# A change to a kernel

A Trainium2 kernel in raw Bass. Each change is traced through the code before it is run; then its result is given, and at the end why.

## The inputs

From the reference program:

~~~python
D_MODEL = 1024
BATCH = 1
SEQ = 512
DEPTH = 2
DEC_BATCH = 8
DEC_SEQ = 1
PAST_LEN = 1024
PAGE_SIZE = 128
F32 = jnp.float32
HEAD_DIM = 64
POOL_WINDOWS = (2, 4, 8, 16)
POOL_GROUPS = len(POOL_WINDOWS)
POOL_DIM = D_MODEL // 4
POOL_GROUP = POOL_DIM // POOL_GROUPS
POOL_BUF = max(POOL_WINDOWS) - 1
NSA_DIM = D_MODEL - POOL_DIM
NSA_HEADS = NSA_DIM // HEAD_DIM
NSA_KV_HEADS = 4
NSA_REP = NSA_HEADS // NSA_KV_HEADS
KV_DIM = NSA_KV_HEADS * HEAD_DIM
CMP_LEN = 32
CMP_STRIDE = 16
SLC_LEN = 64
SLC_TOP = 16
WINDOW = 512
QBLOCK = 128
IN_DIM_EVEN = POOL_DIM + NSA_DIM + 6 * KV_DIM + 3 * NSA_HEADS
RWKV_HEAD = 64
RWKV_HEADS = D_MODEL // RWKV_HEAD
DECAY_LORA = 64
AAA_LORA = 64
MV_LORA = 32
GATE_LORA = 128
LN_X_EPS = 64e-5
D_FF = 4 * D_MODEL
PLE_DIM = 256
RMS_EPS = 1e-6
N_EVEN = (DEPTH + 1) // 2
N_ODD = DEPTH // 2
NEG_INF = -1e30
SEL_BIG = 1e9
kernel_name = 'pool_nsa_rwkv7_hybrid_step'
~~~

The reference program's inputs, by name, type and shape:

~~~text
x_prompt: float32 [1, 512, 1024]
x_sample: float32 [8, 1, 1024]
cache_k: float32 [1, 80, 128, 2, 4, 64]
cache_v: float32 [1, 80, 128, 2, 4, 64]
page_table: int32 [8, 8]
state_win_k: float32 [1, 8, 512, 4, 64]
state_win_v: float32 [1, 8, 512, 4, 64]
state_pool: float32 [1, 8, 15, 256]
state_shift: float32 [1, 8, 1024]
state_wkv: float32 [1, 8, 16, 64, 64]
p_prompt: float32 [2, 1, 512, 256]
p_sample: float32 [2, 8, 1, 256]
norm_mix: float32 [2, 1024]
norm_mlp: float32 [2, 1024]
norm_ple: float32 [2, 1024]
mlp_w1: float32 [2, 1024, 4096]
mlp_w2: float32 [2, 4096, 1024]
ple_proj: float32 [2, 256, 1024]
ple_gate: float32 [2, 1024, 1024]
even_w_in: float32 [1, 1024, 2596]
even_w_out: float32 [1, 1024, 1024]
pool_w: float32 [1, 4, 64, 64]
pool_scale: float32 [1, 256]
q_gain: float32 [1, 64]
k_gain: float32 [1, 3, 64]
cmp_pe: float32 [1, 2, 32, 64]
cmp_w: float32 [1, 2, 32, 64, 64]
rwkv_mu: float32 [1, 6, 1024]
rwkv_wr: float32 [1, 1024, 1024]
rwkv_wk: float32 [1, 1024, 1024]
rwkv_wv: float32 [1, 1024, 1024]
rwkv_wo: float32 [1, 1024, 1024]
rwkv_w0: float32 [1, 1024]
rwkv_w1: float32 [1, 1024, 64]
rwkv_w2: float32 [1, 64, 1024]
rwkv_a0: float32 [1, 1024]
rwkv_a1: float32 [1, 1024, 64]
rwkv_a2: float32 [1, 64, 1024]
rwkv_v0: float32 [0, 1024]
rwkv_v1: float32 [0, 1024, 32]
rwkv_v2: float32 [0, 32, 1024]
rwkv_g1: float32 [1, 1024, 128]
rwkv_g2: float32 [1, 128, 1024]
rwkv_kk: float32 [1, 1024]
rwkv_ka: float32 [1, 1024]
rwkv_rk: float32 [1, 16, 64]
rwkv_lnw: float32 [1, 1024]
rwkv_lnb: float32 [1, 1024]
~~~

## The kernel

This version passes the check below. Parts that the changes do not touch are left out, as marked.

~~~python
import math
from contextlib import ExitStack
import numpy as np
import concourse.bass as bass
from concourse import mybir
F32 = mybir.dt.float32
F32R = mybir.dt.float32r
I32 = mybir.dt.int32
ALU = mybir.AluOpType
ACT = mybir.ActivationFunctionType
AX = mybir.AxisListType
D, SEQ, NS, PAST, PAGE = 1024, 512, 8, 1024, 128
T = SEQ + NS
HT = T // 2
KC = D // 128
HD, HEADS, GROUPS, REP = 64, 12, 4, 3
NQ = SEQ // 128
PAGES = PAST // PAGE
WIN = 512
CL, CS = 32, 16
NC_P = SEQ // CS - 1
# ... lines 22 to 27 stand in the diff
NCH = SEQ // CH
EPS = 1e-6
NEG = -1e30
V_MIX, V_MLP, V_PLE, V_MU = 0, 16, 32, 48
V_W0, V_A0, V_KK, V_KA, V_RK, V_LNW, V_LNB = (96 + 8 * i for i in range(7))
V_PS, V_QG, V_KG = 152, 154, 155
NV = 158
# ... lines 35 to 42 left out
def slopes():
    s = [2.0 ** (-8.0 * (i + 1) / 8) for i in range(8)]
    s += [2.0 ** (-8.0 * (i + 1) / 16) for i in range(0, 16, 2)][:4]
    return np.asarray(s, np.float32)
SLOPE = slopes()
def constants():
# ... lines 49 to 54 stand in the diff
    c["dist"] = np.where(x > 0, NEG, x).astype(np.float32)
    t = (np.arange(NQ)[None, :] * 128 + p)[:, :, None, None]
    j = np.arange(32)[None, None, None, :]
    heads = np.array([(2 * gp + g2) * REP + r for g2 in range(2) for gp in range(2) for r in range(REP)])
    dd = t - (CS * j + CL - 1)
    ok = (dd >= 0) & (j < NC_P)
    c["cmpbias"] = np.where(ok, -SLOPE[heads][None, None, :, None] * dd, NEG).astype(np.float32)
    c["cmpok"] = np.broadcast_to(ok, (128, NQ, 1, 32)).astype(np.float32).copy()
    ic = np.zeros((128, 2, SEQ), np.float32)
    for gi, w in enumerate((2, 4, 8, 16)):
        ic[(gi % 2) * 64:(gi % 2) * 64 + 64, gi // 2] = 1.0 / np.minimum(w, np.arange(SEQ) + 1)
    c["invcnt"] = ic
    row = np.arange(128)
# ... lines 68 to 70 left out
    same = (np.arange(NS)[None, :] == s[:, None])
    b = np.zeros((128, NCOL), np.float32)
    b[:, C_SLC:C_NSLC] = -sl * (PAST - np.arange(PAST))[None, :]
    dw = WIN - np.arange(WIN)
# ... lines 75 to 77 left out
    b[:, C_CMP:] = -sl * (PAST - (CS * np.arange(NC_S) + CL - 1))[None, :]
    c["sbias"] = b
    c["samegs"] = ((g[:, None] == g[None, :]) & (s[:, None] == s[None, :])).astype(np.float32)
    c["own_sample"] = (s[None, :] == np.arange(NS)[:, None]).astype(np.float32)
    c["own_head"] = ((g * REP + r)[:, None] == np.arange(HEADS)[None, :]).astype(np.float32) * live[:, None]
    c["blockno"] = np.broadcast_to(np.arange(1, 15, dtype=np.float32), (128, 14)).copy()
    ss, tt = np.arange(CH)[:, None], np.arange(CH)[None, :]
# ... lines 85 to 98 left out
def build(nc, a, o):
    with ExitStack() as top:
        sb = lambda ctx, name, shape, dt=F32: ctx.enter_context(nc.sbuf_tensor(name, shape, dt))
        sem = lambda name: top.enter_context(nc.semaphore(name))
        P = top.enter_context(nc.psum_tensor("P", [128, 8, 512], F32))
        h = sb(top, "h", [128, KC, T])
        vec = sb(top, "vec", [128, NV])
# ... lines 106 to 108 left out
        headones = sb(top, "headones", [128, 128])
        rstd = sb(top, "rstd", [128, T])
        fixed_in = sem("fixed_in")
        stage_in = sem("stage_in")
# ... lines 113 to 128 left out
        state = {"split": 0, "unit": 0, "tile": 0, "norm": 0, "stage": 0, "stores": 0, "half": 0}
# ... lines 130 to 138 left out
        halves = lambda ap: ap.rearrange("p (a b) -> p a b", a=2)
# ... lines 140 to 191 left out
        def weight_rests(pool, units, ws):
            for u in units:
                pool.wait_ge(whead_ready, u + 1)
                pool.tensor_tensor(ws[:, u % 2, 1, :], ring[:, u % RING, :], ws[:, u % 2, 0, :].bitcast(F32),
                                   ALU.subtract).then_inc(wsplit_ready, 1)
# ... lines 197 to 199 left out
        def split_head(act, src, dst):
            act.activation(dst, src, ACT.Copy).then_inc(xhead_ready, 1)
        def split_rest(dve, n, src, xh, dst):
            dve.wait_ge(xhead_ready, n + 1)
            dve.tensor_tensor(dst, src, xh.bitcast(F32), ALU.subtract).then_inc(xsplit_ready, 1)
# ... lines 205 to 207 left out
        def norm_act(act, i, dst, halves_of=None, units=None, ws=None):
            for k in range(KC):
                act.activation(dst[:, k, :], h[:, k, :], ACT.Square).then_inc(sq_ready, 1)
# ... lines 211 to 214 left out
            act.activation(rstd[:, :], rstd[:, :], ACT.Sqrt).then_inc(rstd_ready, 1)
# ... lines 216 to 226 left out
        def norm_dve(dve, step, i, dst, col, halves_of=None, n=0):
            dve.wait_ge(ssum_ready, i + 1)
            step(dve.tensor_scalar(halves(rstd[:, :]), P[:, 6:8, 0:HT], 1.0 / D, EPS, ALU.mult, ALU.add))
            dve.reciprocal(rstd[:, :], rstd[:, :]).then_inc(rvar_ready, 1)
# ... lines 231 to 239 left out
        def tail(layer, u0):
            HC = FF // 128 // 2
            with ExitStack() as ctx:
# ... lines 243 to 270 left out
                def _(sp):
                    stream_weights(sp, u0 + 16)
                    sp.wait_ge(xsplit_ready, x_1 + KC)
                    sp.dma_start(pl, a["p"][layer]).then_inc(stage_in, 16)
                    stream_weights(sp, u0 + TAIL + RING)
                @block.gpsimd
                def _(pool):
                    weight_rests(pool, range(u0, u0 + TAIL), ws)
                @block.tensor
                def _(pe):
                    norm_pe(pe, n1, full)
                    for b, (up, t_up, down, t_down) in enumerate(halves_):
                        dense(pe, t_up, up, ws, u, chunk_ready=ready(pe, x_1))
                        dense(pe, t_down, down, ws, hid, per_group=2, chunk_ready=ready(pe, x_hid[b]))
                    pe.wait_ge(tile_free, t_gate)
                    norm_pe(pe, n2, full)
                    dense(pe, t_gate, gate, ws, u, chunk_ready=ready(pe, x_2))
                    dense(pe, t_proj, proj, ws, pls, nk=2, cols=D, times=4, chunk_ready=ready(pe, x_pl))
                @block.scalar
                def _(act):
# ... lines 291 to 309 left out
                    act.wait_ge(stage_in, landed)
# ... lines 311 to 316 left out
                    for m in range(KC):
                        act.wait_ge(tile_done, t_gate + m + 1)
                        act.activation(halves(full[:, m, :]), tile(t_gate + m), ACT.Sigmoid).then_inc(tile_free, 1)
# ... lines 320 to 322 left out
                def _(dve):
                    step = Chain(dve, dve_step, "dve")
                    norm_dve(dve, step, n1, full, V_MLP + KC * layer, u, x_1)
                    for b, (up, t_up, down, t_down) in enumerate(halves_):
# ... lines 327 to 336 left out
                        for m in range(KC):
                            dve.wait_ge(tile_done, t_down + m + 1)
                            hv = halves(h[:, m, :])
                            dve.tensor_tensor(hv, hv, tile(t_down + m), ALU.add).then_inc(tile_free, 1)
# ... lines 341 to 350 left out
        def layer0():
            with ExitStack() as c0:
                xn = sb(c0, "xn0", [128, KC, T])
                Z = sb(c0, "Z", [128, 20, T])
# ... lines 355 to 359 left out
                KB = lambda b, gp: 8 + 2 * b + gp
# ... lines 361 to 369 left out
        def add_product(x, units, name):
            with ExitStack() as ctx:
# ... lines 372 to 375 left out
                with nc.Block(no_gpsimd_drain=True) as block:
                    @block.sync
                    def _(sp):
                        stream_weights(sp, units[-1] + 1 + RING)
                    @block.gpsimd
                    def _(pool):
                        weight_rests(pool, units, ws)
                    @block.tensor
                    def _(pe):
                        dense(pe, first, units, ws, xs, chunk_ready=lambda k: pe.wait_ge(xsplit_ready, x0 + k + 1))
                    @block.scalar
                    def _(act):
                        weight_head(act, units[0], units, ws)
                        for k in range(KC):
                            split_head(act, x[:, k, :], xs[0][:, k, :])
                        for u in units[1:]:
                            weight_head(act, u, units, ws)
                    @block.vector
                    def _(dve):
                        for k in range(KC):
                            split_rest(dve, x0 + k, x[:, k, :], xs[0][:, k, :], xs[1][:, k, :])
                        for m in range(KC):
                            dve.wait_ge(tile_done, first + m + 1)
                            hv = halves(h[:, m, :])
                            dve.tensor_tensor(hv, hv, tile(first + m), ALU.add).then_inc(tile_free, 1)
        def project_in(xn, Z, gates):
            with ExitStack() as ctx:
                wgl = sb(ctx, "wgl", [128, KC, 3 * HEADS])
# ... lines 404 to 421 stand in the diff
                with nc.Block(no_gpsimd_drain=True) as block:
                    @block.gpsimd
                    def _(pool):
# ... lines 425 to 431 stand in the diff
                        norm_pe(pe, i, xn)
                        dense(pe, first, units, ws, xs, chunk_ready=lambda k: pe.wait_ge(xsplit_ready, x0 + k + 1))
                        pe.wait_ge(stage_in, landed)
                        pe.wait_ge(tile_free, last)
                        for t in range(NQ + 1):
                            n = 128 if t < NQ else NS
                            for k in range(KC):
                                mm = pe.matmul(P[0:n, 0, t * 36:t * 36 + 36], xn[:, k, t * 128:t * 128 + n],
                                               wgl[:, k, :], start=k == 0, stop=k == KC - 1)
# ... lines 441 to 452 stand in the diff
                        norm_act(act, i, xn, xs, units, ws)
                        for m in range(20):
                            act.wait_ge(tile_done, first + m + 1)
                            act.activation(halves(Z[:, m, :]), tile(first + m), ACT.Copy).then_inc(tile_free, 1)
                            if m % 2:
                                weight_head(act, units[m // 2] + 2, units, ws)
                        act.wait_ge(logits_ready, 1)
                        act.activation(gates[:, 0:NQ, :], P[:, 0, 0:NQ * 36].rearrange("p (t c) -> p t c", t=NQ),
# ... lines 461 to 488 stand in the diff
                wa = sb(ctx, "wa", [128, 2, 15 + SEQ])
                wb = sb(ctx, "wb", [128, 2, 15 + SEQ])
                dev = sb(ctx, "dev", [128, 2, T])
                inv = sb(ctx, "inv", [128, 2, SEQ])
# ... lines 493 to 501 left out
                state["stage"] += 48
                landed = state["stage"]
                state["stores"] += 48
                W = (2, 4, 8, 16)
                with nc.Block(no_gpsimd_drain=True) as block:
                    @block.sync
                    def _(sp):
                        sp.dma_start(inv[:, :, :], a["invcnt"]).then_inc(stage_in, 16)
                        sp.dma_start(past[:, :, :, :], a["state_pool"]).then_inc(stage_in, 16)
                        sp.dma_start(pw[:, :, :], a["pool_w"]).then_inc(stage_in, 16)
                        sp.dma_start(o["kv"], Z[:, 8:20, :]).then_inc(stores, 16)
                        sp.dma_start(o["pool_p"], Z[:, 0:2, SEQ - 15:SEQ]).then_inc(stores, 16)
                        sp.wait_ge(rows_ready, 1)
                        sp.dma_start(o["pool_s"], newpast[:, :, :, :]).then_inc(stores, 16)
                        sp.wait_ge(stores, state["stores"])
                    @block.tensor
                    def _(pe):
# ... lines 519 to 530 left out
                        pe.wait_ge(stage_in, landed)
# ... lines 532 to 538 left out
                    def _(act):
                        for b in range(2):
                            for gp in range(2):
                                act.wait_ge(turned, 2 * b + gp + 1)
                                act.activation(Vt[:, b, :, gp * 128:(gp + 1) * 128],
                                               P[:, 2 * b + gp, :].rearrange("p (t d) -> p t d", t=NQ),
                                               ACT.Copy).then_inc(vcopied, 1)
                        act.wait_ge(turned, 5)
                        act.activation(Vn[:, :, :], P[0:NS, 4, :].rearrange("p (b d) -> p b d", b=2),
                                       ACT.Copy).then_inc(vcopied, 1)
                    @block.vector
                    def _(dve):
# ... lines 551 to 554 left out
                        dve.wait_ge(stage_in, landed)
                        dve.tensor_copy(newpast[:, :, :, 0:14], past[:, :, :, 1:15])
                        dve.tensor_copy(newpast[:, :, :, 14], Z[:, 0:2, SEQ:T]).then_inc(rows_ready, 1)
                        src = ext
                        for gi, w in enumerate(W):
                            dst = (wa, wb)[gi % 2]
# ... lines 561 to 565 left out
                            src = dst
# ... lines 567 to 573 left out
                        dve.sem_inc(dev_ready, 1)
# ... lines 575 to 579 left out
        def compress_and_score(mix, Z, KCb, VCt, VCp, KB, pages):
            with ExitStack() as ctx:
# ... lines 582 to 609 left out
                NK = (NS + 1) * 2 * NC_S
                kflat = KCb[:, :, :, :].rearrange("p s g c -> p (s g c)")
                sq = raw[0][:, 0, :, :].rearrange("p g c -> p (g c)")[:, 0:NK]
                kr = raw[0][:, 1, :, :].rearrange("p g c -> p (g c)")[:, 0:NK]
                N3 = NK // 3
                with nc.Block(no_gpsimd_drain=True) as block:
                    @block.sync
                    def _(sp):
                        sp.dma_start(pages[:, :], a["page_table"]).then_inc(pages_in, 16)
                        sp.wait_ge(pages_in, 16)
                        for s in range(NS + 1):
                            if s < NS:
# ... lines 622 to 632 left out
                                if s == 0:
                                    sp.dma_start(pe_[:, :, :], a["cmp_pe"]).then_inc(stage_in, 16)
                                    sp.dma_start(cw[:, :, :, :], a["cmp_w"]).then_inc(stage_in, 16)
# ... lines 636 to 642 left out
                    def _(pe):
                        pe.wait_ge(q_ready, 1)
                        for s in range(NS + 1):
                            if s < NS:
# ... lines 647 to 654 left out
                                if s == 0:
                                    pe.wait_ge(stage_in, landed)
# ... lines 657 to 661 left out
                            for kv in range(2):
# ... lines 663 to 665 left out
                                for l in range(CL):
                                    rows = slice(l, l + CS * (nc_ - 1) + 1, CS)
                                    src = raw[s % 2][:, kv, :, rows] if s < NS else Z[:, KB(kv, 0):KB(kv, 0) + 2, rows]
# ... lines 669 to 699 left out
                    def _(act):
                        act.wait_ge(cmp_free, 2 * NS + 2)
                        act.activation(sq, kflat, ACT.Square).then_inc(ksq_ready, 1)
                        act.wait_ge(kvar_ready, 1)
                        act.activation(kr, kr, ACT.Sqrt).then_inc(kroot_ready, 1)
                        act.wait_ge(vturned, 1)
                        for half in range(2):
                            act.activation(VCt[0:NC_S, 4 * half:4 * half + 4, :],
                                           P[0:NC_S, 4 + 2 * half:6 + 2 * half, :]
                                           .rearrange("p b (s d) -> p (b s) d", s=2),
                                           ACT.Copy).then_inc(vct_copied, 1)
                        act.wait_ge(vturned, 2)
                        act.activation(VCp[:, :], P[:, 4, 0:256], ACT.Copy).then_inc(vct_copied, 1)
                    @block.vector
                    def _(dve):
# ... lines 715 to 729 left out
                        dve.sem_inc(q_ready, 1)
                        dve.wait_ge(peb_done, 1)
                        step(dve.tensor_copy(peb[:, :], P[:, 3, 0:2]))
                        for s in range(NS + 1):
                            for kv, dst in ((0, KCb), (1, VCb)):
                                n = NC_S if s < NS else NC_P
                                dve.wait_ge(cmp_done, 2 * s + kv + 1)
                                dve.tensor_scalar(dst[:, s, :, 0:n],
                                                  P[:, 4 + 2 * kv + s % 2, 0:2 * n].rearrange("p (g c) -> p g c", g=2),
                                                  peb[:, kv:kv + 1], None, ALU.add).then_inc(cmp_free, 1)
# ... lines 740 to 742 left out
                        dve.reciprocal(kr, kr).then_inc(kvar_ready, 1)
# ... lines 744 to 746 left out
        def sample_attention(mix, gates, Vn, VCt, pages):
            with ExitStack() as ctx:
                S = sb(ctx, "S", [128, NCOL])
# ... lines 750 to 789 left out
                with nc.Block(no_gpsimd_drain=True) as block:
                    @block.sync
                    def _(sp):
                        for dst, src in ((bias[:, :], "sbias"), (samegs[:, :], "samegs"), (blockno[:, :], "blockno"),
                                         (own_sample[:, :], "own_sample"), (own_head[:, :], "own_head")):
                            sp.dma_start(dst, a[src]).then_inc(stage_in, 16)
                        for s in range(0, NS, 2):
                            load_values(sp, s)
                        for p in range(2):
                            sp.wait_ge(stored[p], 16 * NS // 2)
# ... lines 800 to 848 left out
                    def _(dve):
                        step = Chain(dve, dve_step, "dve")
                        dve.wait_ge(stage_in, landed)
                        add = lambda c, n, ps: step(dve.tensor_tensor(S[:, c:c + n], ps, bias[:, c:c + n], ALU.add))
# ... lines 853 to 860 left out
                        def scale(b, gate):
# ... lines 862 to 901 left out
        def prompt_attention(mix, Z, gates, Vt, VCp, KCb, KB):
            with ExitStack() as ctx:
# ... lines 904 to 910 left out
                S = sb(ctx, "S_", [128, SB, 2, 512])
# ... lines 912 to 934 left out
                with nc.Block(no_gpsimd_drain=True) as block:
                    @block.sync
                    def _(sp):
                        sp.dma_start(cbias[:, :, :, :], a["cmpbias"]).then_inc(stage_in, 16)
                        sp.dma_start(cok[:, :, :, :], a["cmpok"]).then_inc(stage_in, 16)
                        sp.dma_start(dist[:, :], a["dist"]).then_inc(stage_in, 16)
                        stream_weights(sp, U_OUT + RING)
# ... lines 942 to 1037 left out
                    def _(dve):
                        step = Chain(dve, dve_step, "dve")
                        dve.wait_ge(stage_in, landed)
# ... lines 1041 to 1049 left out
                        dve.tensor_tensor(rows, rows, wide(mx), ALU.subtract).then_inc(cmx_ready, 1)
# ... lines 1051 to 1098 left out
        def layer1():
            with ExitStack() as c0:
                R = sb(c0, "R", [128, KC, T])
                with ExitStack() as c1:
                    K, V = (sb(c1, n, [128, KC, T]) for n in ("K", "V"))
# ... lines 1104 to 1107 left out
                    L = sb(c1, "L", [128, KC, T])
                    A = sb(c1, "A", [128, KC, T])
                    N_ = sb(c1, "N_", [128, KC, T])
# ... lines 1111 to 1115 left out
        def mix_and_project(R, K, V, tw, ta, tg):
            with ExitStack() as ctx:
# ... lines 1118 to 1129 left out
                normed = sem("normed")
                ORDER = ((1, (lw, tw, 64, ACT.Tanh)), (4, (la, ta, 64, ACT.Copy)), (5, (lg, tg, 128, ACT.Sigmoid)),
# ... lines 1132 to 1139 left out
                with nc.Block(no_gpsimd_drain=True) as block:
                    @block.sync
                    def _(sp):
                        for dst, src in ((prev, a["state_shift"]),
                                         (V[:, 0, 0:512], a["rwkv_w1"].rearrange("p k c -> p (k c)")),
                                         (V[:, 1, 0:512], a["rwkv_a1"].rearrange("p k c -> p (k c)")),
                                         (V[:, 2:4, 0:512], a["rwkv_g1"].rearrange("p (b k) c -> p b (k c)", b=2))):
                            sp.dma_start(dst, src).then_inc(stage_in, 16)
                        stream_weights(sp, U_WO)
                        sp.wait_ge(normed, 1)
                        sp.dma_start(o["shift"], xn[:, :, SEQ - 1:T]).then_inc(stores, 16)
                        stream_weights(sp, U_WO + 1)
                        sp.wait_ge(stores, state["stores"])
                    @block.gpsimd
                    def _(pool):
                        weight_rests(pool, range(U_R, U_WO), ws)
# ... lines 1156 to 1172 left out
                    def _(act):
                        units = range(U_R, U_WO)
                        norm_act(act, i, xn, None, units, ws)
                        for j in range(3):
                            _, dst, n, f = ORDER[j][1]
                            act.wait_ge(low_used, KC * (j + 1))
                            act.activation(halves(dst[0:n, :]), P[0:n, 2 * j:2 * j + 2, 0:HT], f).then_inc(low_free, 1)
                        for j, dst in enumerate((R, K, V)):
# ... lines 1181 to 1185 left out
                            for m in range(KC):
                                act.wait_ge(tile_done, firsts[j] + m + 1)
                                act.activation(halves(dst[:, m, :]), tile(firsts[j] + m), ACT.Copy)\
# ... lines 1189 to 1192 left out
                    def _(dve):
# ... lines 1194 to 1196 left out
                        dve.wait_ge(stage_in, landed)
                        dve.tensor_tensor(xx[:, :, 1:SEQ], xn[:, :, 0:SEQ - 1], xn[:, :, 1:SEQ], ALU.subtract)\
                           .then_inc(normed, 1)
                        dve.tensor_scalar(xx[:, :, 0:1], xn[:, :, 0:1], -1.0, None, ALU.mult)
                        step(dve.tensor_tensor(xx[:, :, SEQ:T], prev, xn[:, :, SEQ:T], ALU.subtract))
                        dve.wait_ge(normed, 1)
                        for j, (mu, _) in enumerate(ORDER):
                            for k in range(KC):
# ... lines 1205 to 1208 left out
                                dve.scalar_tensor_tensor(out=xf[:, k % 2, :], in0=xx[:, k, :], scalar=vec[:, c:c + 1],
                                                         in1=xn[:, k, :], op0=ALU.mult, op1=ALU.add)\
# ... lines 1211 to 1213 left out
                                        dve.wait_ge(tile_done, firsts[j - 3])
                                    split_rest(dve, x0 + n - 3 * KC, xf[:, k % 2, :], xm[0][:, k, :], xm[1][:, k, :])
        def rates(R, K, L, A, N_, tw, ta):
            with ExitStack() as ctx:
# ... lines 1218 to 1238 stand in the diff
                                pe.wait_ge(lo_free, n - 1)
                            w, x = ((w2, tw), (a2, ta))[n // KC]
                            m = n % KC
                            for hf in range(2):
# ... lines 1243 to 1256 stand in the diff
                            dst, col = ((L, V_W0), (A, V_A0))[n // KC]
                            m = n % KC
# ... lines 1259 to 1295 stand in the diff
                level = sb(ctx, "level", [128, 6, CH])
                ident2 = sb(ctx, "ident2", [128, 64])
                restart = sb(ctx, "restart", [128, KC, CH + 1])
                Eend = sb(ctx, "Eend", [128, 3, KC])
# ... lines 1300 to 1317 left out
                S = sb(ctx, "S1", [128, KC, CH])
# ... lines 1319 to 1323 left out
                state["stage"] += 64
# ... lines 1325 to 1332 left out
                with nc.Block(no_gpsimd_drain=True) as block:
                    @block.sync
                    def _(sp):
                        for dst, src in ((tri[:, :], "tri"), (level[:, :, :], "level"), (ident2[:, :], "ident2"),
                                         (restart[:, :, :], "restart")):
                            sp.dma_start(dst, a[src]).then_inc(stage_in, 16)
                        sp.wait_ge(x_ready, NCH + 1)
                        sp.dma_start(o["wkv_p"], X[:, :, :]).then_inc(stores, 16)
                        sp.wait_ge(stores, state["stores"])
                    G_BANK = (2, 3, 6, 7)
                    @block.tensor
                    def _(pe):
                        pe.wait_ge(stage_in, landed)
# ... lines 1346 to 1471 left out
                    def _(act):
                        by_n = lambda bank: P[:, bank, :].rearrange("p (n t) -> p n t", n=KC)
                        def exps(c):
                            act.wait_ge(ls_ready, c + 1)
                            act.activation(Ep, Lc, ACT.Exp).then_inc(ep_done, 1)
                            act.activation(Em, Lc, ACT.Exp, scale=-1.0).then_inc(em_done, 1)
# ... lines 1478 to 1515 left out
                    def _(pool):
                        pool.wait_ge(stage_in, landed)
# ... lines 1518 to 1533 left out
                    def _(dve):
                        step = Chain(dve, dve_step, "dve")
                        dve.wait_ge(stage_in, landed)
# ... lines 1537 to 1539 left out
                        def decays(c):
                            step(dve.memset(Ls[:, :, 0:1], 0.0))
                            step(dve.tensor_copy(Ls[:, :, 1:], L[:, :, c * CH:(c + 1) * CH]))
                            dve.tensor_tensor_scan(flat(Lc), flat(restart[:, :, :]), flat(Ls), 0.0,
                                                   ALU.mult, ALU.add).then_inc(ls_ready, 1)
# ... lines 1545 to 1551 left out
                        def tilde_targets(c):
# ... lines 1553 to 1560 left out
                            dve.sem_inc(til_ready, 1)
# ... lines 1562 to 1585 left out
                        def tu(c, lv):
                            w = 1 << lv
                            for hf in range(2):
                                dve.wait_ge(tu_done, y_no(c, lv, hf))
                                dve.wait_ge(tu_ready, tu_no(c, lv - 1, hf))
                                if lv < LEV:
                                    x = TU[:, hf, 0:512 + 2 * w].rearrange("p (q c) -> p q c", q=2)[:, :, 0:256]
                                    x = x.rearrange("p q (m two w) -> p q m two w", two=2, w=w)[:, :, :, 0, :]
                                    dve.tensor_tensor(x, x, P[:, hf, 128:384].rearrange(
                                        "p (q m w) -> p q m w", q=2, w=w), ALU.add).then_inc(tu_ready, 1)
# ... lines 1596 to 1629 left out
        def sample_state(R, K, V, L, A, N_):
            with ExitStack() as ctx:
                ident2 = sb(ctx, "ident3", [128, 64])
                S = sb(ctx, "Ss", [128, NS, KC, HD])
# ... lines 1634 to 1647 left out
                    def _(sp):
                        sp.dma_start(ident2[:, :], a["ident2"]).then_inc(stage_in, 16)
                        sp.dma_start(S[:, :, :, :], a["state_wkv"]).then_inc(stage_in, 16)
                        stream_weights(sp, U_WO + RING)
                        sp.wait_ge(out_ready, 1)
                        sp.dma_start(o["wkv_s"], S[:, :, :, :]).then_inc(stores, 16)
                        sp.wait_ge(stores, state["stores"])
                    @block.tensor
                    def _(pe):
                        for v in range(VECS):
                            for s in range(NS):
                                n = NS * v + s
                                pe.wait_ge(dg_ready, n + 1)
                                if v:
                                    pe.wait_ge(spread_read, n - NS + 1)
                                pe.matmul(P[:, s, :], headones[:, :], dg[:, s, :, :].rearrange("p n j -> p (n j)"),
                                          start=True, stop=True).then_inc(spread, 1)
                    @block.scalar
                    def _(act):
                        act.activation(L[:, :, SEQ:T], L[:, :, SEQ:T], ACT.Exp).then_inc(dec_ready, 1)
                    @block.gpsimd
                    def _(pool):
                        pool.wait_ge(stage_in, landed)
                        pool.wait_ge(dec_ready, 1)
                        for v, x in enumerate((N_, L, A, K, R)):
                            for s in range(NS):
                                if v:
                                    pool.wait_ge(spread, NS * (v - 1) + s + 1)
                                pool.tensor_tensor(dg[:, s, :, :],
                                                   ident2[:, :].unsqueeze(1).to_broadcast([128, KC, HD]),
                                                   x[:, :, SEQ + s:SEQ + s + 1].to_broadcast([128, KC, HD]),
                                                   ALU.mult).then_inc(dg_ready, 1)
# ... lines 1680 to 1706 left out
        def output(R, K, V, O, B, tg):
            with ExitStack() as ctx:
# ... lines 1709 to 1727 left out
                with nc.Block(no_gpsimd_drain=True) as block:
                    @block.sync
                    def _(sp):
                        sp.dma_start(g2[:, :], a["rwkv_g2"]).then_inc(stage_in, 16)
                    @block.gpsimd
                    def _(pool):
                        step = Chain(pool, rk_step, "rk")
                        for m in range(KC):
                            if m >= 3:
                                pool.wait_ge(gated, m - 2)
                            x = rkv[:, m % 3, :]
                            step(pool.tensor_tensor(x, R[:, m, :], K[:, m, :], ALU.mult))
                            pool.tensor_tensor(x, x, vec[:, V_RK + m:V_RK + m + 1].to_broadcast([128, T]), ALU.mult)\
                                .then_inc(rk_ready, 1)
# ... lines 1742 to 1773 left out
                    def _(act):
                        def square(m):
                            act.wait_ge(centred, m + 1)
                            if m >= 3:
                                act.wait_ge(var_done, m - 2)
                            act.activation(csq[:, m % 3, :], O[:, m, :], ACT.Square).then_inc(csq_ready, 1)
# ... lines 1780 to 1787 left out
                    def _(dve):
                        step = Chain(dve, dve_step, "dve")
                        sums = lambda bank: P[:, bank:bank + 2, 0:HT]
                        col = lambda c, m: vec[:, c + m:c + m + 1]
# ... lines 1792 to 1822 left out
            def _(sp):
                sp.dma_start(h[:, :, :], a["x"]).then_inc(fixed_in, 16)
                sp.dma_start(vec[:, :], a["vec"]).then_inc(fixed_in, 16)
                sp.dma_start(ones[:, :], a["ones"]).then_inc(fixed_in, 16)
                sp.dma_start(ident[:, :], a["ident"]).then_inc(fixed_in, 16)
                sp.dma_start(headones[:, :], a["headones"]).then_inc(fixed_in, 16)
                stream_weights(sp, RING)
                sp.wait_ge(fixed_in, 80)
# ... lines 1831 to 1836 left out
            def _(sp):
                sp.dma_start(o["y"], h[:, :, :]).then_inc(stores, 16)
                state["stores"] += 16
                sp.wait_ge(stores, state["stores"])
def kernel(**inputs):
# ... lines 1842 to 1867 left out
    vec = np.concatenate(
# ... lines 1869 to 1934 left out
~~~

## The check

Each version is built for the chip and then run in the instruction-level simulator with its race detector on. The run must end, and the outputs must be finite and agree with the reference within bounds. A version can fail by a data race, a semaphore race, a deadlock, NaN or inf, wrong values, a read of memory that it has not written, or a refusal by the build. The simulator fills memory that was never written with NaN and refuses most reads of bytes that still belong to an earlier tile.

## Change 1, to the kernel above

~~~diff
--- before.py
+++ after.py
@@ -22,6 +22,7 @@
 NC_S = PAST // CS - 1
 UW = 2048
 RING = 4
+HROWS = 20
 FF = 4 * D
 RH = 16
 CH = 64
@@ -49,6 +50,10 @@
     c = {}
     c["ident"] = np.eye(128, dtype=np.float32)
     c["ones"] = np.ones((128, 128), np.float32)
+    to_rows = (2 * np.arange(10)[None, :, None] + np.arange(128)[:, None, None] // 64
+               == np.arange(HROWS)[None, None, :]).astype(np.float32)
+    c["to_rows"] = to_rows
+    c["from_rows"] = to_rows.transpose(2, 1, 0).copy()
     c["headones"] = np.kron(np.eye(2), np.ones((64, 64))).astype(np.float32)
     p = np.arange(128)[:, None]
     x = np.arange(512)[None, :] - 384 - p
@@ -404,18 +409,24 @@
                 ws = sb(ctx, "ws_in", [128, 2, 2, UW], F32R)
                 xs = [sb(ctx, f"x{n}_in", [128, KC, T], F32R) for n in "hl"]
                 zsq = sb(ctx, "zsq", [128, 2, T])
-                zr = sb(ctx, "zr", [128, 2, T])
+                zr = sb(ctx, "zr", [HROWS, T])
+                to_rows = sb(ctx, "to_rows", [128, 10, HROWS])
+                from_rows = sb(ctx, "from_rows", [HROWS, 10, 128])
+                qg = sb(ctx, "qg", [128, 1])
                 logits_ready = sem("logits_ready")
                 zsq_ready = sem("zsq_ready")
+                zsq_used = sem("zsq_used")
                 zss_ready = sem("zss_ready")
                 zvar_ready = sem("zvar_ready")
                 zroot_ready = sem("zroot_ready")
+                zb_done = sem("zb_done")
+                zb_read = sem("zb_read")
                 normed = list(range(2, 8)) + [12, 13, 16, 17]
                 units = list(range(U_IN, U_IN + 10))
                 first = plan(units)
                 i = state["norm"]
                 state["norm"] += 1
-                state["stage"] += 16
+                state["stage"] += 48
                 landed = state["stage"]
                 last = first + 20
                 x0 = take_splits(KC)
@@ -425,7 +436,8 @@
                         weight_rests(pool, units, ws)
                     @block.sync
                     def _(sp):
-                        sp.dma_start(wgl[:, :, :], a["wgl"]).then_inc(stage_in, 16)
+                        for dst, src in ((wgl, "wgl"), (to_rows, "to_rows"), (from_rows, "from_rows")):
+                            sp.dma_start(dst[:, :, :], a[src]).then_inc(stage_in, 16)
                         stream_weights(sp, U_OUT)
                     @block.tensor
                     def _(pe):
@@ -441,12 +453,21 @@
                         mm.then_inc(logits_ready, 1)
                         for j in range(len(normed)):
                             pe.wait_ge(zsq_ready, j + 1)
+                            for hf in range(2):
+                                mm = pe.matmul(P[0:HROWS, 4 + hf, 0:HT], to_rows[:, j, :],
+                                               zsq[:, j % 2, hf * HT:(hf + 1) * HT], start=j == 0,
+                                               stop=j == len(normed) - 1)
+                            mm.then_inc(zsq_used, 1)
+                        pe.wait_ge(zsq_used, len(normed))
+                        pe.sem_inc(zss_ready, 1)
+                        pe.wait_ge(zroot_ready, 1)
+                        for j in range(len(normed)):
                             if j >= 2:
-                                pe.wait_ge(zvar_ready, j - 1)
+                                pe.wait_ge(zb_read, j - 1)
                             for hf in range(2):
-                                mm = pe.matmul(P[:, 4 + 2 * (j % 2) + hf, 0:HT], headones[:, :],
-                                               zsq[:, j % 2, hf * HT:(hf + 1) * HT], start=True, stop=True)
-                            mm.then_inc(zss_ready, 1)
+                                mm = pe.matmul(P[:, (6, 2)[j % 2] + hf, 0:HT], from_rows[:, j, :],
+                                               zr[:, hf * HT:(hf + 1) * HT], start=True, stop=True)
+                            mm.then_inc(zb_done, 1)
                     @block.scalar
                     def _(act):
                         step = Chain(act, act_step, "act")
@@ -461,28 +482,28 @@
                                        ACT.Sigmoid)
                         step(act.activation(gates[0:NS, NQ, :], P[0:NS, 0, NQ * 36:NQ * 36 + 36], ACT.Sigmoid))
                         act.wait_ge(tile_free, last)
-                        for j in range(len(normed) + 2):
+                        for j, c in enumerate(normed):
                             if j >= 2:
-                                act.wait_ge(zvar_ready, j - 1)
-                                act.activation(zr[:, j % 2, :], zr[:, j % 2, :], ACT.Sqrt,
-                                               scale=1.0 / 64 if j - 2 < 6 else 1.0).then_inc(zroot_ready, 1)
-                            if j < len(normed):
-                                act.activation(zsq[:, j % 2, :], Z[:, normed[j], :], ACT.Square)\
-                                   .then_inc(zsq_ready, 1)
+                                act.wait_ge(zsq_used, j - 1)
+                            act.activation(zsq[:, j % 2, :], Z[:, c, :], ACT.Square).then_inc(zsq_ready, 1)
+                        act.wait_ge(zvar_ready, 1)
+                        act.activation(zr[:, :], zr[:, :], ACT.Sqrt).then_inc(zroot_ready, 1)
                     @block.vector
                     def _(dve):
                         step = Chain(dve, dve_step, "dve")
                         norm_dve(dve, step, i, xn, V_MIX, xs, x0)
+                        step(dve.tensor_scalar(qg[:, :], vec[:, V_QG:V_QG + 1], HD ** -0.5, None, ALU.mult))
+                        dve.wait_ge(zss_ready, 1)
+                        step(dve.tensor_scalar(halves(zr[:, :]), P[0:HROWS, 4:6, 0:HT], 1.0 / HD, EPS,
+                                               ALU.mult, ALU.add))
+                        dve.reciprocal(zr[:, :], zr[:, :]).then_inc(zvar_ready, 1)
                         for j, c in enumerate(normed):
-                            dve.wait_ge(zss_ready, j + 1)
-                            step(dve.tensor_scalar(halves(zr[:, j % 2, :]),
-                                                   P[:, 4 + 2 * (j % 2):6 + 2 * (j % 2), 0:HT],
-                                                   1.0 / HD, EPS, ALU.mult, ALU.add))
-                            dve.reciprocal(zr[:, j % 2, :], zr[:, j % 2, :]).then_inc(zvar_ready, 1)
-                            dve.wait_ge(zroot_ready, j + 1)
-                            col = V_QG if j < 6 else V_KG + 1 + (j - 6) // 2
-                            step(dve.scalar_tensor_tensor(out=Z[:, c, :], in0=Z[:, c, :], scalar=vec[:, col:col + 1],
-                                                          in1=zr[:, j % 2, :], op0=ALU.mult, op1=ALU.mult))
+                            dve.wait_ge(zb_done, j + 1)
+                            col = V_KG + 1 + (j - 6) // 2
+                            dve.scalar_tensor_tensor(out=halves(Z[:, c, :]), in0=halves(Z[:, c, :]),
+                                                     scalar=qg[:, :] if j < 6 else vec[:, col:col + 1],
+                                                     in1=P[:, (6, 2)[j % 2]:(6, 2)[j % 2] + 2, 0:HT],
+                                                     op0=ALU.mult, op1=ALU.mult).then_inc(zb_read, 1)
         def pool_and_values(mix, Z, Vt, Vn):
             with ExitStack() as ctx:
                 ext = sb(ctx, "ext", [128, 2, 15 + SEQ])
@@ -1218,21 +1239,44 @@
                 w2 = sb(ctx, "w2", [64, D])
                 a2 = sb(ctx, "a2", [64, D])
                 sq = sb(ctx, "sq2", [128, 2, T])
+                s = sb(ctx, "s2", [128, T])
+                inv = sb(ctx, "kkinv", [HROWS, T])
+                to_rows = sb(ctx, "to_rows2", [128, 10, HROWS])
+                from_rows = sb(ctx, "from_rows2", [HROWS, 10, 128])
                 lo_done = sem("lo_done")
                 lo_free = sem("lo_free")
+                kk_ready = sem("kk_ready")
                 kk_sq = sem("kk_sq")
-                kk_ss = sem("kk_ss")
-                kk_read = sem("kk_read")
+                kk_used = sem("kk_used")
                 kk_root = sem("kk_root")
-                state["stage"] += 32
+                kk_inv = sem("kk_inv")
+                kb_done = sem("kb_done")
+                kb_read = sem("kb_read")
+                state["stage"] += 64
                 landed = state["stage"]
                 with nc.Block(no_gpsimd_drain=True) as block:
                     @block.sync
                     def _(sp):
-                        sp.dma_start(w2[:, :], a["rwkv_w2"]).then_inc(stage_in, 16)
-                        sp.dma_start(a2[:, :], a["rwkv_a2"]).then_inc(stage_in, 16)
+                        for dst, src in ((w2[:, :], "rwkv_w2"), (a2[:, :], "rwkv_a2"), (to_rows[:, :, :], "to_rows"),
+                                         (from_rows[:, :, :], "from_rows")):
+                            sp.dma_start(dst, a[src]).then_inc(stage_in, 16)
+                    @block.gpsimd
+                    def _(pool):
+                        for m in range(KC):
+                            c = V_KK + m
+                            pool.tensor_tensor(N_[:, m, :], K[:, m, :], vec[:, c:c + 1].to_broadcast([128, T]),
+                                               ALU.mult).then_inc(kk_ready, 1)
+                        for m in range(KC):
+                            pool.wait_ge(kb_read, m + 1)
+                            pool.tensor_tensor(A[:, m, :], A[:, m, :], N_[:, m, :], ALU.mult)
                     @block.tensor
                     def _(pe):
+                        def head_sums(m):
+                            pe.wait_ge(kk_sq, m + 1)
+                            for hf in range(2):
+                                mm = pe.matmul(P[0:HROWS, 4 + hf, 0:HT], to_rows[:, m, :],
+                                               sq[:, m % 2, hf * HT:(hf + 1) * HT], start=m == 0, stop=m == KC - 1)
+                            mm.then_inc(kk_used, 1)
                         pe.wait_ge(stage_in, landed)
                         for n in range(2 * KC):
                             if n >= 2:
@@ -1243,14 +1287,18 @@
                                 mm = pe.matmul(P[:, 2 * (n % 2) + hf, 0:HT], w[:, m * 128:(m + 1) * 128],
                                                x[:, hf * HT:(hf + 1) * HT], start=True, stop=True)
                             mm.then_inc(lo_done, 1)
+                            if n % 2 and n > 1:
+                                head_sums(n // 2 - 1)
+                        head_sums(KC - 1)
+                        pe.wait_ge(kk_inv, 1)
+                        pe.wait_ge(lo_free, 2 * KC)
                         for m in range(KC):
-                            pe.wait_ge(kk_sq, m + 1)
                             if m >= 2:
-                                pe.wait_ge(kk_root, m - 1)
+                                pe.wait_ge(kb_read, m - 1)
                             for hf in range(2):
-                                mm = pe.matmul(P[:, 4 + 2 * (m % 2) + hf, 0:HT], headones[:, :],
-                                               sq[:, m % 2, hf * HT:(hf + 1) * HT], start=True, stop=True)
-                            mm.then_inc(kk_ss, 1)
+                                mm = pe.matmul(P[:, (6, 0)[m % 2] + hf, 0:HT], from_rows[:, m, :],
+                                               inv[:, hf * HT:(hf + 1) * HT], start=True, stop=True)
+                            mm.then_inc(kb_done, 1)
                     @block.scalar
                     def _(act):
                         for n in range(2 * KC):
@@ -1259,37 +1307,35 @@
                             act.wait_ge(lo_done, n + 1)
                             act.activation(halves(dst[:, m, :]), P[:, 2 * (n % 2):2 * (n % 2) + 2, 0:HT], ACT.Sigmoid,
                                            bias=vec[:, col + m:col + m + 1]).then_inc(lo_free, 1)
-                        for m in range(KC):
-                            act.wait_ge(kk_ss, m + 1)
-                            act.activation(halves(sq[:, m % 2, :]), P[:, 4 + 2 * (m % 2):6 + 2 * (m % 2), 0:HT],
-                                           ACT.Sqrt).then_inc(kk_root, 1)
+                            if n % 2:
+                                m = n // 2
+                                act.wait_ge(kk_ready, m + 1)
+                                if m >= 2:
+                                    act.wait_ge(kk_used, m - 1)
+                                act.activation(sq[:, m % 2, :], N_[:, m, :], ACT.Square).then_inc(kk_sq, 1)
+                        act.wait_ge(kk_used, KC)
+                        act.activation(halves(inv[:, :]), P[0:HROWS, 4:6, 0:HT], ACT.Sqrt).then_inc(kk_root, 1)
                     @block.vector
                     def _(dve):
                         step = Chain(dve, dve_step, "dve")
-                        def square(m):
-                            c = V_KK + m
-                            step(dve.tensor_scalar(N_[:, m, :], K[:, m, :], vec[:, c:c + 1], None, ALU.mult))
-                            dve.tensor_tensor(sq[:, m % 2, :], N_[:, m, :], N_[:, m, :], ALU.mult).then_inc(kk_sq, 1)
-                        square(0)
-                        square(1)
-                        for m in range(KC):
-                            s = sq[:, m % 2, :]
-                            dve.wait_ge(kk_root, m + 1)
-                            step(dve.tensor_scalar(s, s, 1e-12, None, ALU.max))
-                            step(dve.reciprocal(s, s))
-                            step(dve.tensor_tensor(N_[:, m, :], N_[:, m, :], s, ALU.mult))
-                            if m + 2 < KC:
-                                square(m + 2)
-                        dve.wait_ge(lo_free, 2 * KC)
+                        dve.wait_ge(lo_free, KC)
                         Lf = L[:, :, :].rearrange("p k t -> p (k t)")
                         step(dve.tensor_scalar(Lf, Lf, -math.exp(-0.5), None, ALU.mult))
+                        dve.wait_ge(kk_ready, KC)
                         for m in range(KC):
-                            s = sq[:, m % 2, :]
                             c = V_KA + m
-                            step(dve.tensor_scalar(s, A[:, m, :], 1.0, vec[:, c:c + 1], ALU.subtract, ALU.mult))
-                            step(dve.scalar_tensor_tensor(out=K[:, m, :], in0=s, scalar=1.0, in1=K[:, m, :],
+                            dve.wait_ge(lo_free, KC + m + 1)
+                            step(dve.tensor_scalar(s[:, :], A[:, m, :], 1.0, vec[:, c:c + 1], ALU.subtract, ALU.mult))
+                            step(dve.scalar_tensor_tensor(out=K[:, m, :], in0=s[:, :], scalar=1.0, in1=K[:, m, :],
                                                           op0=ALU.add, op1=ALU.mult))
-                            step(dve.tensor_tensor(A[:, m, :], A[:, m, :], N_[:, m, :], ALU.mult))
+                        dve.wait_ge(kk_root, 1)
+                        step(dve.tensor_scalar(inv[:, :], inv[:, :], 1e-12, None, ALU.max))
+                        dve.reciprocal(inv[:, :], inv[:, :]).then_inc(kk_inv, 1)
+                        for m in range(KC):
+                            dve.wait_ge(kb_done, m + 1)
+                            dve.tensor_tensor(halves(N_[:, m, :]), halves(N_[:, m, :]),
+                                              P[:, (6, 0)[m % 2]:(6, 0)[m % 2] + 2, 0:HT], ALU.mult)\
+                               .then_inc(kb_read, 1)
         def chunks(R, K, V, L, A, N_):
             with ExitStack() as ctx:
                 tri = sb(ctx, "tri", [128, 128])
~~~

### Trace

1. The hunks, in order.
   - `HROWS = 20`; constants `to_rows` [128,10,20] and `from_rows` [20,10,128].
   - `project_in` buffers: `zr` becomes [20,T]; `to_rows`, `from_rows` and `qg` are added; semaphores `zsq_used`, `zb_done`, `zb_read` are added; stage count +48.
   - `project_in` sync: three loads.
   - `project_in` tensor: sums into banks 4 and 5, then broadcasts into banks 6-7 or 2-3.
   - `project_in` scalar: ten squares, one root.
   - `project_in` vector: `qg`, one reciprocal, ten multiplies from PSUM.
   - `rates` buffers and semaphores: `s2`, `kkinv`, both selectors, `kk_*` and `kb_*`; stage count +64.
   - `rates` gpsimd: a new program writing `N_` and `A`.
   - `rates` tensor, scalar, vector: sums in banks 4-5, broadcasts in 6-7 or 0-1, and the multiply into `A` leaves the Vector engine.

2. Constants. For selector index j and partition p, `2 * j + p // 64` picks the row. Index 0 gives rows 0 and 1; index 9 gives rows 18 and 19. `transpose(2, 1, 0)` gives [20,10,128], matching the tile. `normed` has 6+2+2 = 10 entries, so all 20 rows are filled in `project_in`. Three loads of 16 make 48, and the tensor engine waits `landed` before its first use. The `rates` loads are four, 64, also waited. The lines passing `c` to `a` are left out.

3. Can the new accumulation in `project_in` lose a partial sum? `start=j == 0` clears banks 4 and 5 in quadrant 0. The later nine matmuls accumulate at the same columns, and no other matmul enters those banks. The two halves are in different banks. Old tile contents are free after `pe.wait_ge(tile_free, last)`. The sum is intact.

4. The `zsq` ring. At j=2 the scalar engine waits `zsq_used` 1, the completion of both halves for j=0; at j=9 it waits 8, slot 1's use by j=7. The tensor engine waits `zsq_ready` 1 to 10, then `zsq_used` 10, then increments `zss_ready`. Each wait precedes only later work, so there is no cycle.

5. The row reciprocal. The vector engine reads banks 4 and 5 after `zss_ready`, and `step` separates the affine from `reciprocal`. `zvar_ready` admits Sqrt, and `zroot_ready` admits the broadcasts. The old q scale was sqrt(r/64) = sqrt(r)/8; now `qg` holds gain times `HD ** -0.5` = 1/8. The values agree.

6. Broadcast banks. j=0 writes 6-7, j=1 writes 2-3, and j=2 waits `zb_read` 1, so bank 6 has been read. At j=9 the wait is 8, the read of j=7. First use of 6-7 follows the normalisation's read, since the vector engine reached `zss_ready` only after `norm_dve`. The multiply takes one PSUM tensor and one SBUF tensor, which the Trainium skill's PSUM page allows (at most one PSUM tensor input). `qg` was stepped before use. `Z` is rewritten only after all squares completed.

7. Space. `project_in` grows by 800 + 5120 + 4 bytes, less 2080, plus possible padding. `rates` grows by 2080 + 2080 + 800 + 5120 = 10080 bytes. The neighbours at lines 355-359 and 1104-1107 are left out, so neither total can be formed. This leaves a small unresolved risk.

8. `rates`, tensor against scalar: does the interleaving deadlock? n=0 and n=1 run, and the scalar engine squares m=0 after n=1. PE at n=3 waits `lo_free` 2, then `head_sums(0)` waits `kk_sq` 1. At n=5 the scalar engine needs `kk_used` 1, already issued after n=3. At n=15 it squares m=7 and waits `kk_used` 6, whose `head_sums(5)` followed n=13. `head_sums(7)` closes the row. The Pool products for `kk_ready` wait on nothing. It does not lock.

9. Unused rows 16-19 in `rates`: do they make NaN? Their columns in `to_rows` are zero for m<8, so the sums are 0, the root 0, the maximum 1e-12 and the reciprocal 1e12. `from_rows` has zero there for m<8, and 1e12 times 0 is 0. Finite.

10. Bank and buffer reuse in `rates`. Broadcast banks 0-1 need the sigmoids finished: `pe.wait_ge(lo_free, 2 * KC)` does that. m=2 waits `kb_read` 1. Pool writes all `N_` and reads `K`; the vector engine waits `kk_ready` 8 before rewriting `K`. `L` is complete at `lo_free` 8, and `A[m]` at 9+m. `s` is reused only between stepped instructions.

11. The moved multiply: `pool.wait_ge(kb_read, m + 1)` then `pool.tensor_tensor(A[:, m, :], A[:, m, :], N_[:, m, :], ALU.mult)`. For m=0 the normalised `N_` has landed, and the vector engine's stepped reads of `A` precede it. So inputs are ordered. The partitions match core by core, so no cross-core read arises here.

12. Who waits for its completion? The line has no `then_inc`. At m=7 Pool starts after `kb_read` 8, the last vector instruction, so Pool finishes last. The removed form was `step(dve.tensor_tensor(A[...]))`, which waited on itself before leaving the block. Now only the block's end remains, and the block is `nc.Block(no_gpsimd_drain=True)`, whose name says Pool is not drained.

13. Could the end barrier still cover it? The Trainium skill's PSUM page says a sequencer increment fires once prior instructions are dispatched, not completed, and that a drain or an engine-attached increment is needed. The GPSIMD page likewise ties completion to the instruction's own semaphore. The printed Pool work elsewhere signals: `wsplit_ready`, `dg_ready`, `rk_ready`. `A` is handed to `chunks` and `sample_state`. In the latter, `x` includes `A` on Pool's own queue, but `chunks(R, K, V, L, A, N_)` uses it first, mostly in lines left out. A read there by the vector or scalar engine meets a Pool write that nothing orders. The unsignalled write at m=7 is the most exposed.

14. Weighing. The normalisation rewrite closes everywhere. The one open access is Pool's product into `A`, with neither increment nor drain before the next block's readers. If the barrier does not itself wait for Pool, the race detector meets it on every schedule. Space comes next and is unprovable here. The forecast is a data race on `A`, tempered by the unseen barrier.

Verdict before the run: it fails with a data race (chance of passing: 35 in 100).

### Result

The version failed with a data race.

~~~text
RaceCondition: Single-core race (core 0)
READ(A) without proper synchronization with prior op WRITE(A) which is Pool instruction #84, but this READ is only synchronized with Pool instructions through #76.
Prior Instruction I-14165 :  PL TensorTensor wait:S[kb_read]>=8 out=[dt.float32@A_set+3640:[[4160, 128], [1, 520]]] in=[dt.float32@A_set+3640:[[4160, 128], [1, 520]], dt.float32@N__set+3640:[[4160, 128], [1, 520]]] op=AluOpType.mult 
Current Instruction I-18842 : DVE TensorTensor wait:S[w_em_done]>=1 out=[dt.float32@BK_set:[[1024, 128], [1, 512]]] in=[dt.float32@A_set:[[4160, 128], [520, 8], [1, 64]], dt.float32@E_set+521:[[1040, 128], [65, 8], [1, 64]]] op=AluOpType.mult 
~~~

## Trying a fix

Step 12 named it: Pool instructions #77 to #84 are the eight unsignalled products into `A`; synchronization through #76 stops at the last `kk_ready` product. I-18842 on the Vector engine reads `A`. A repair must signal completion and wait before the block ends, for every later reader.

~~~diff
--- before.py
+++ after.py
@@ -1269,5 +1269,5 @@
                         for m in range(KC):
                             pool.wait_ge(kb_read, m + 1)
-                            pool.tensor_tensor(A[:, m, :], A[:, m, :], N_[:, m, :], ALU.mult)
+                            pool.tensor_tensor(A[:, m, :], A[:, m, :], N_[:, m, :], ALU.mult).then_inc(kk_ready, 1)
                     @block.tensor
                     def _(pe):
@@ -1337,4 +1337,5 @@
                                               P[:, (6, 0)[m % 2]:(6, 0)[m % 2] + 2, 0:HT], ALU.mult)\
                                .then_inc(kb_read, 1)
+                        dve.wait_ge(kk_ready, 2 * KC)
         def chunks(R, K, V, L, A, N_):
             with ExitStack() as ctx:
~~~

`kk_ready` reaches 16 only when all eight products into `A` have completed, and the Vector engine waits for that after its last `kb_read`, so no cycle forms. Increments 9 to 16 follow `kb_read`, hence follow every earlier wait on `kk_ready`. No buffer or semaphore is added. The remaining risk is a later fault or wrong values in left-out lines that the race hid; this is small. Chance of passing: 90 in 100.

The patched version passed the check.

The run, in the simulator only, confirms that the new wait orders the products into `A` ahead of the next block's readers. Only the Vector engine waits here; later readers on the tensor and scalar engines, if any, rest on the block's end or on later signals, which are not printed. The patch cures the fault and keeps the product on Pool. "must signal completion and wait before the block ends" is too strict: a wait ahead of each later reader would also serve. The end wait also puts the product ahead of the Vector engine's next-block work that does not touch `A`.

## Why change 1 failed

A reader is ordered only behind writes whose completion it, or something it waits on, has seen; the rule comes from the message and the Trainium skill's PSUM and GPSIMD pages. Before the change, `step(dve.tensor_tensor(A[:, m, :], ...))` kept the product on the reader's own engine, inside the `Chain`. A chip is exposed too: dispatch or queue order is not completion, so stale `A` could be read. Whether timing would hide it is not run.

The trace in hindsight. Steps 12 and 13 decided it, and both hold: the product carries no `then_inc`, and its reader is in `chunks`. Step 13 placed that reader in left-out lines, and step 14 left the barrier open; the message settles both. Step 7 could not total the space; the patched version's pass settles that it fits.

To carry over. When a write of a buffer moves to another engine, and above all to Pool in a block built with `no_gpsimd_drain=True`, check that its completion is signalled, by its own increment, a later one that covers it, or a drain, and that each later reader on another engine waits for that signal, directly or through a chain of waits.
